# A change to a kernel

A Trainium2 kernel in Tile for eight cores. Each change is traced through the code before it is run; then its result is given, and at the end why.

## The inputs

From the reference program:

~~~python
D_MODEL = 1024
BATCH = 1
SEQ = 512
DEPTH = 1
CHUNK = 64
PLE_DIM = 256
SG_BLOCK = 128
SG_GROUPS = 4
SG_WIDTH = 512
SG_GROUP_CH = SG_WIDTH // SG_GROUPS
SB_HEADS = 8
SB_HEAD_DIM = 64
SB_WIDTH = SB_HEADS * SB_HEAD_DIM
SB_QBLOCK = 128
IN_SIZES = (SG_WIDTH, SG_WIDTH, SB_WIDTH, SB_WIDTH, SB_WIDTH, D_MODEL, D_MODEL)
IN_PROJ_WIDTH = 2 * SG_WIDTH + 3 * SB_WIDTH + 2 * D_MODEL
IN_SPLITS = (SG_WIDTH, 2 * SG_WIDTH, 2 * SG_WIDTH + SB_WIDTH, 2 * SG_WIDTH + 2 * SB_WIDTH,
             2 * SG_WIDTH + 3 * SB_WIDTH, 2 * SG_WIDTH + 3 * SB_WIDTH + D_MODEL)
N_EXPERTS = 64
N_GROUPS = 8
TOPK_GROUPS = 4
TOP_K = 8
EXPERT_FF = 256
SHARED_FF = 256
ROUTED_SCALE = 2.5
MOE_BLOCK = 128
LN_EPS = 1e-5
DEEPNORM_ALPHA = (2.0 * DEPTH) ** 0.25
DEEPNORM_BETA = (8.0 * DEPTH) ** -0.25
kernel_name = "hybrid_sgmlp_stickbreak_moe_deepnorm"
_drawn_inputs = setup_float32
def setup_float32(seed: int = 0) -> dict:
    key = jax.random.key(0)
    ks = jax.random.split(key, 26)
    L = DEPTH
    D = D_MODEL
    def nrm(k, shape, scale):
        return jax.random.normal(k, shape, jnp.float32) * scale
    return {
        "x": nrm(ks[0], (BATCH, SEQ, D), 1.0),
        "p": nrm(ks[1], (DEPTH, BATCH, SEQ, PLE_DIM), 1.0),
        "ln_in_g": 1.0 + nrm(ks[2], (D,), 0.02),
        "ln_in_b": nrm(ks[3], (D,), 0.02),
        "w_in": nrm(ks[4], (L, D, IN_PROJ_WIDTH), D ** -0.5),
        "sg_ln_g": 1.0 + nrm(ks[5], (L, SG_WIDTH), 0.02),
        "sg_ln_b": nrm(ks[6], (L, SG_WIDTH), 0.02),
        "sg_w_s": nrm(ks[7], (L, SG_GROUPS, SG_BLOCK, SG_BLOCK), SG_BLOCK ** -0.5),
        "sg_b_s": 1.0 + nrm(ks[8], (L, SG_GROUPS, SG_BLOCK), 0.1),
        "w_branch_a": nrm(ks[9], (L, SG_WIDTH, D), SG_WIDTH ** -0.5),
        "w_branch_b": nrm(ks[10], (L, SB_WIDTH, D), SB_WIDTH ** -0.5),
        "w_out": nrm(ks[11], (L, D, D), D ** -0.5 * DEEPNORM_BETA),
        "ln1_g": 1.0 + nrm(ks[12], (L, D), 0.02),
        "ln1_b": nrm(ks[13], (L, D), 0.02),
        "router_w": nrm(ks[14], (L, D, N_EXPERTS), D ** -0.5),
        "router_bias": nrm(ks[15], (L, N_EXPERTS), 0.01),
        "moe_w_gate": nrm(ks[16], (L, N_EXPERTS, D, EXPERT_FF), D ** -0.5),
        "moe_w_up": nrm(ks[17], (L, N_EXPERTS, D, EXPERT_FF), D ** -0.5),
        "moe_w_down": nrm(ks[18], (L, N_EXPERTS, EXPERT_FF, D), EXPERT_FF ** -0.5 * DEEPNORM_BETA),
        "sh_w_gate": nrm(ks[19], (L, D, SHARED_FF), D ** -0.5),
        "sh_w_up": nrm(ks[20], (L, D, SHARED_FF), D ** -0.5),
        "sh_w_down": nrm(ks[21], (L, SHARED_FF, D), SHARED_FF ** -0.5 * DEEPNORM_BETA),
        "ple_w_proj": nrm(ks[22], (L, PLE_DIM, D), PLE_DIM ** -0.5 * DEEPNORM_BETA),
        "ple_w_gate": nrm(ks[23], (L, D, D), D ** -0.5),
        "ln2_g": 1.0 + nrm(ks[24], (L, D), 0.02),
        "ln2_b": nrm(ks[25], (L, D), 0.02),
    }
def setup_float32(seed=0):
    import zlib
    import numpy as np
    out = dict(_drawn_inputs(seed))
    spreads = {}
    factors = {'sg_ln_g': 3.49, 'sg_ln_b': 3.434, 'ln2_g': 2.854, 'ln2_b': 2.807}
    for name, (base, spread) in spreads.items():
        noise = np.random.default_rng([zlib.crc32(name.encode()), seed]).standard_normal(out[name].shape)
        drawn = base * np.exp(spread * noise) if base else spread * noise
        out[name] = __import__('jax').numpy.asarray(drawn.astype(out[name].dtype))
    for name, factor in factors.items():
        out[name] = (out[name] * factor).astype(out[name].dtype)
    return out
def setup_inputs():
    return {k: jnp.asarray(v).astype(jnp.bfloat16) for k, v in setup_float32(0).items()}
~~~

## The kernel

This version passes the check below.

~~~python
import numpy as np
import concourse.bass as bass
from concourse import mybir
BF = mybir.dt.bfloat16
HF = mybir.dt.float16
F32 = mybir.dt.float32
I32 = mybir.dt.int32
AF = mybir.ActivationFunctionType
ALU = mybir.AluOpType
AX = ("core_a", "core_b", "hbm")
G8 = [list(range(8))]
ALPHA = 2.0 ** 0.25
EPS = 1e-5
CAP = 112
def input_shard_spec():
    return {
        "x": (None, AX, None),
        "p": (None, None, AX, None),
        "sg_ln_g": (None, AX),
        "sg_ln_b": (None, AX),
        "sg_w_s": (None, ("core_a", "core_b"), None, None),
        "sg_b_s": (None, ("core_a", "core_b"), None),
        "moe_w_gate": (None, AX, None, None),
        "moe_w_up": (None, AX, None, None),
        "moe_w_down": (None, AX, None, None),
    }
def _consts():
    i = np.arange(128)
    c16 = np.zeros((128, 640), np.float16)
    c16[:, 0:128] = np.eye(128)
    c16[:, 128:256] = np.where((127 - i)[None, :] >= i[:, None], -30000.0, 0.0)
    c16[:, 256:384] = i[None, :] + 1
    c16[:, 384:512] = i[:, None] < i[None, :]
    c16[:, 512:640] = 1.0
    c32 = np.zeros((128, 132), np.float32)
    c32[:, 0:128] = 0.5 * ((i[:, None] % 64) == (i[None, :] % 64))
    c32[:, 129] = EPS
    c32[:, 130] = 512 + i
    c32[:, 131] = -(512 + i)
    tok = np.zeros((128, 4, 2), np.float16)
    tok[:, :, 0] = np.arange(4)[None, :] * 128 + i[:, None]
    tok[:, :, 1] = 1.0
    par = np.zeros((8, 128), np.float32)
    for r in range(8):
        par[r, (r % 2) * 64:(r % 2) * 64 + 64] = 2.5
    sel = np.repeat(np.eye(4, dtype=np.float16), 64, axis=1)
    return c16, c32, tok.reshape(128, 8), par, sel
def kernel(tc, ins, outs):
    nc = tc.nc
    sync, act, pool, dve, pe = nc.sync, nc.scalar, nc.gpsimd, nc.vector, nc.tensor
    pid = sync.partition_id()
    d16, d32, dtok, dpar, dsel = (nc.inline_tensor(a, name=n) for a, n in zip(_consts(), ("cst16", "cst32", "csttok", "cstpar", "cstsel")))
    with tc.sbuf_pool(name="s", bufs=1) as sp, tc.sbuf_pool(name="wk", bufs=2) as wk, \
            tc.psum_pool(name="ps", bufs=8) as pp, tc.tile_pool(name="dr", bufs=1, space=bass.MemoryType.DRAM) as dr, \
            tc.manual_schedule():
        SYNC = mybir.DependencyInfo(mybir.DependencyClass.Sync, mybir.DependencyReason.DATA)
        big, gates, short = [], [], []
        def ld(out, in_, depth=3):
            d = sync.dma_start(out=out, in_=in_)
            if depth and short:
                depth = 4
            if depth and len(big) >= depth:
                tc.add_manual_dep(d.ins, big[-depth].ins.name, SYNC, reason="pace")
            while gates:
                tc.add_manual_dep(d.ins, gates.pop().ins.name, SYNC, reason="gate")
            if depth:
                big.append(d)
            return d
        def ps(name, shape=(128, 512), dt=F32):
            return pp.tile(list(shape), dt, tag="b", name=name)
        def warm(func):
            act.activation(scr[:, 1:2], scr[:, 0:1], func)
        def row(ap):
            return ap.rearrange("(a d) -> a d", a=1)
        def spread(vec, v, n, name):
            t = ps(name)
            for h in range(2):
                pe.matmul(t[h * 64:(h + 1) * 64], vsel[0:n, v * 64:(v + 1) * 64], vec[0:n, h * 512:(h + 1) * 512], start=True, stop=True)
            return t
        xs = sp.tile([128, 512], BF, tag="ob", name="xs")
        x0 = ins["x"][0]
        sync.dma_start(out=xs[0:64], in_=x0[:, 0:512])
        sync.dma_start(out=xs[64:128], in_=x0[:, 512:1024])
        wab = sp.tile([128, 8, 1024], BF, tag="wab", name="wab")
        wa = ins["w_branch_a"][0].rearrange("(r p) c -> p r c", p=64)
        ld(wab[0:64, 0:2], wa[:, 0:2])
        c32 = sp.tile([128, 132], F32, name="c32")
        act.dma_start(out=c32[:], in_=d32[:, :])
        vin = sp.tile([2, 1024], BF, name="vin")
        act.dma_start(out=vin[0:1], in_=row(ins["ln_in_g"]))
        act.dma_start(out=vin[1:2], in_=row(ins["ln_in_b"]))
        act.dma_start(out=wab[0:64, 2:4], in_=wa[:, 2:4])
        vsel = sp.tile([4, 256], HF, name="vsel")
        pool.dma_start(out=vsel[:], in_=dsel[:, :])
        c16 = sp.tile([128, 640], HF, name="c16")
        pool.dma_start(out=c16[:], in_=d16[:, :])
        w1 = sp.tile([128, 8, 320], BF, tag="wde6", name="w1")
        win = ins["w_in"][0].rearrange("(k p) c -> p k c", p=128)
        for j, sec in ((1, 2), (2, 3), (3, 1), (4, 4), (0, 0)):
            ld(w1[:, :, j * 64:(j + 1) * 64], win[:, :, bass.ds(pid * 64 + sec * 512, 64)], depth=4)
        wgt = sp.tile([128, 8, 256], BF, tag="wde7", name="wgt")
        ld(wgt[:], win[:, :, bass.ds(pid * 256 + 2560, 256)])
        ident = c16[:, 0:128]
        mneg = c16[:, 128:256]
        iota1 = c16[:, 256:256 + CAP]
        pair = c32[:, 0:128]
        nhalf = sp.tile([128, 4], F32, name="nhalf")
        pool.memset(nhalf[:], -0.5)
        hz = sp.tile([128, 512], BF, name="hz")
        pool.memset(hz[:], 0.0)
        scr = sp.tile([1, 2], F32, name="scr")
        pool.memset(scr[:], 0.0)
        scr2 = sp.tile([1, 2], F32, name="scr2")
        ones = sp.tile([1, 64], BF, name="ones")
        pool.memset(ones[:], 1.0)
        PT = [None] + [sp.tile([128, 513], F32, tag=f"PT{i}", name=f"PT{i}") for i in range(1, 4)]
        for i in range(1, 4):
            pool.memset(PT[i][:, 0:1], 1.0)
        vln = sp.tile([4, 1024], BF, name="vln")
        for i, nm in enumerate(("ln1_g", "ln1_b", "ln2_g", "ln2_b")):
            pool.dma_start(out=vln[i:i + 1], in_=row(ins[nm][0]))
        idb = sp.tile([128, 128], BF, name="idb")
        def heat(n, w=512, after=None):
            h = ps("heat")
            if after is not None:
                hw = wk.tile([128, 2], BF, tag="lnd", name="hw")
                dve.tensor_copy(hw[:], after)
                pe.matmul(h[0:2, 0:w], hw[:], hz[:, 0:w], start=True, stop=True)
            for i in range(n):
                pe.matmul(h[:, 0:w], hz[:, 0:128], hz[:, 0:w], start=True, stop=True)
        def layer_norm(src, g, b, out, tag, stats=None):
            if stats is None:
                st = wk.tile([128, 6], F32, tag="st", name=f"st_{tag}")
                dve.bn_stats(out=st[:], in_=src)
                stats = st[:]
            mv = wk.tile([128, 2], F32, tag="mv", name=f"mv_{tag}")
            dve.bn_aggr(out=mv[:], in_=stats)
            pm = ps(f"pm_{tag}", (128, 2))
            pe.matmul(pm[:], pair, c32[:, 128:130], start=True, stop=False)
            pe.matmul(pm[:], pair, mv[:], start=False, stop=True)
            if g is None:
                g = spread(vin, 0, 2, "ging")
                b = spread(vin, 1, 2, "ginb")
            d = wk.tile([128, 1], F32, tag="lnd", name=f"d_{tag}")
            dve.tensor_tensor(out=d[:], in0=mv[:, 0:1], in1=pm[:, 0:1], op=ALU.subtract)
            v = wk.tile([128, 1], F32, tag="lnv", name=f"v_{tag}")
            dve.scalar_tensor_tensor(out=v[:], in0=d[:], scalar=d[:], in1=pm[:, 1:2], op0=ALU.mult, op1=ALU.add)
            rs = wk.tile([128, 1], F32, tag="lnr", name=f"rs_{tag}")
            pool.tensor_tensor(out=rs[:], in0=v[:], in1=nhalf[:, 0:1], op=ALU.pow)
            xg = sp.tile([128, 513], F32, tag="PT2", name=f"xg_{tag}")[:, 0:512] if tag != "in" else wk.tile([128, 512], F32, tag="X", name="xg_in")
            for c, t in enumerate(src if isinstance(src, list) else [src]):
                cs = slice(c * 256, (c + 1) * 256) if isinstance(src, list) else slice(0, 512)
                dve.scalar_tensor_tensor(out=xg[:, cs], in0=t[:, 0:cs.stop - cs.start], scalar=pm[:, 0:1], in1=g[:, cs], op0=ALU.subtract, op1=ALU.mult)
            for c in (out if isinstance(out, list) else [out]):
                dve.scalar_tensor_tensor(out=c[0], in0=xg[:, c[1]], scalar=rs[:], in1=b[:, c[1]], op0=ALU.mult, op1=ALU.add)
        warm(AF.Sigmoid)
        xh = sp.tile([128, 512], HF, name="xh")
        layer_norm(xs[:], None, None, (xh[:], slice(0, 512)), "in")
        hTo = sp.tile([128, 8, 64], HF, name="hTo")
        pts = [ps(f"ptx{i}", (128, 2, 2, 64), HF) for i in range(2)]
        for j in range(4):
            pe.transpose(pts[j // 2][:, j % 2].rearrange("p a b -> p (a b)"), xh[:, j * 128:(j + 1) * 128], ident)
        hv = hTo[:].rearrange("p (h i j) t -> p i j h t", h=2, i=2)
        act.copy(hv[:, 0], pts[0][:])
        gates.append(dve.tensor_copy(hv[:, 1], pts[1][:]))
        heat(9)
        dve.tensor_copy(idb[:], ident)
        hT = sp.tile([128, 8, 8, 64], HF, tag="wgu7", name="hT")
        with tc.collective(replica_groups=G8, shared_outs=[hT[:]], sems=1) as cc:
            (s,) = cc.sems
            inc = cc.remote_dma_broadcast_einops(hT[:].rearrange("p r k t -> p r (k t)"), hTo[:].rearrange("p k t -> p (k t)"), remote_sem=s, repeat="R p f -> S p R f")
            cc.wait_inc(s, inc, acquire=[hT[:]])
        qp = ps("qp", (128, 8, 64))
        kp = ps("kp", (128, 8, 64))
        for k in range(8):
            mm = pe.matmul(qp[0:64], w1[:, k, 64:128], hT[:, :, k], start=k == 0, stop=k == 7)
            pe.matmul(kp[64:128], w1[:, k, 128:192], hT[:, :, k], start=k == 0, stop=k == 7)
        wsr = sp.tile([128, 128], BF, tag="iot", name="wsr")
        ld(wsr[:], ins["sg_w_s"][0, 0], 0)
        bsr = sp.tile([1, 128], BF, name="bsr")
        ld(bsr[:], ins["sg_b_s"][0], 0)
        wb = ins["w_branch_b"][0].rearrange("(r p) c -> p r c", p=64)
        sgb = sp.tile([128, 2, 64], BF, name="sgb")
        ld(sgb[:, 0], ins["sg_ln_g"][0].partition_broadcast(128), 0)
        ld(wab[64:128, 0:4], wb[:, 0:4])
        ld(sgb[:, 1], ins["sg_ln_b"][0].partition_broadcast(128), 0)
        wo = sp.tile([128, 8, 1024], BF, tag="wo", name="wo")
        wov = ins["w_out"][0].rearrange("(k p) c -> p k c", p=128)
        ctok = sp.tile([128, 8], HF, name="ctok")
        par = sp.tile([128, 1], F32, name="par")
        wgu, wde = {}, {}
        def load_expert(e, part=(0, 1, 2)):
            if 0 in part:
                wgu[e] = sp.tile([128, 2, 8, 256], BF, tag=f"wgu{e}", name=f"wgu{e}")
                ld(wgu[e][:, 0], ins["moe_w_gate"][0, e].rearrange("(k p) c -> p k c", p=128))
            if 1 in part:
                ld(wgu[e][:, 1], ins["moe_w_up"][0, e].rearrange("(k p) c -> p k c", p=128))
            if 2 in part:
                wde[e] = sp.tile([128, 2, 1024], BF, tag=f"wde{e}", name=f"wde{e}")
                ld(wde[e][:], ins["moe_w_down"][0, e].rearrange("(k p) c -> p k c", p=128))
        qT = sp.tile([64, 512], HF, tag="qT", name="qT")
        kT = sp.tile([64, 512], HF, tag="kT", name="kT")
        act.copy(qT[:], qp[0:64].rearrange("p a b -> p (a b)"))
        dve.tensor_copy(kT[:], kp[64:128].rearrange("p a b -> p (a b)"))
        tv = ps("tv", (128, 4, 128))
        def tvmm(n):
            for k in range(8):
                for h in range(2):
                    pe.matmul(tv[h * 64:(h + 1) * 64, n], hT[:, 2 * n + h, k], w1[:, k, 192:320], start=k == 0, stop=k == 7)
        gms, tps = {}, {}
        aTa = sp.tile([128, 4, 512], HF, tag="aTa", name="aTa")
        def zmm(i):
            w = 128 * (i + 1)
            z = ps(f"z{i}")
            pe.matmul(z[:, 0:w], qT[:, i * 128:(i + 1) * 128], kT[:, w - 1::-1], start=True, stop=False)
            pe.matmul(z[:, 0:128], ident, mneg, start=False, stop=True)
            gm = wk.tile([128, 512 if i > 1 else 256], F32, tag="X" if i > 1 else "gm", name=f"gm{i}")
            act.activation(gm[:, 0:w], z[:, 0:w], AF.Sigmoid, scale=-0.125)
            gms[i] = gm
        aas = {}
        def stick(i):
            w = 128 * (i + 1)
            gm = gms[i]
            if i == 0:
                PT[0] = sp.tile([128, 513], F32, tag="PT0", name="PT0")
                dve.memset(PT[0][:, 0:1], 1.0)
            dve.tensor_tensor_scan(out=PT[i][:, 1:w + 1], data0=gm[:, 0:w], data1=gm[:, 0:w], initial=1.0, op0=ALU.mult, op1=ALU.bypass)
            aa = wk.tile([128, 512], HF, tag="hs", name=f"aa{i}")
            dve.tensor_tensor(out=aa[:, w - 1::-1], in0=PT[i][:, 0:w], in1=PT[i][:, 1:w + 1], op=ALU.subtract)
            aas[i] = aa
        def aflip(i):
            tp = ps(f"tp{i}", (128, 4, 128), HF)
            for j in range(i + 1):
                pe.transpose(tp[:, j], aas[i][:, j * 128:(j + 1) * 128], ident)
            act.copy(aTa[:, 0:i + 1, i * 128:(i + 1) * 128], tp[:, 0:i + 1])
        heat(1)
        for i in (3, 2, 1, 0):
            zmm(i)
        for n in range(4):
            tvmm(n)
        warm(AF.Gelu_apprx_tanh)
        vg = sp.tile([128, 4, 64], F32, tag="rT", name="vg")
        act.activation(vg[:], tv[:, :, 0:64], AF.Gelu_apprx_tanh)
        vr = sp.tile([128, 4, 64], HF, tag="idB", name="vr")
        act.copy(vr[:], tv[:, :, 64:128])
        stick(3)
        aflip(3)
        uT = ps("uT", (128, 8, 64))
        for k in range(8):
            pe.matmul(uT[0:64], w1[:, k, 0:64], hT[:, :, k], start=k == 0, stop=k == 7)
        ug = sp.tile([64, 512], HF, name="ug")
        act.activation(ug[:], uT[0:64].rearrange("p a b -> p (a b)"), AF.Gelu_apprx_tanh)
        gs = wk.tile([128, 2, 512], HF, tag="XT", name="gs", bufs=3)
        gps = {}
        def gmm(j, ks=range(8)):
            if 0 in ks:
                gps[j] = ps(f"gp{j}", (128, 8, 64))
            gp = gps[j]
            for k in ks:
                pe.matmul(gp[:], wgt[:, k, j * 128:(j + 1) * 128], hT[:, :, k], start=k == 0, stop=k == 7)
            if 7 in ks:
                act.activation(gs[:, j], gp[:].rearrange("p a b -> p (a b)"), AF.Tanh, scale=0.5)
        stick(2)
        aflip(2)
        sst = sp.tile([128, 4, 6], F32, name="sst")
        for n in range(4):
            bn = dve.bn_stats(out=sst[:, n], in_=vg[:, n])
        ld(wab[0:64, 4:8], wa[:, 4:8])
        ld(wab[64:128, 4:8], wb[:, 4:8])
        for k in range(0, 6, 2):
            if k == 2:
                gates.append(bn)
            ld(wo[:, k:k + 2], wov[:, k:k + 2])
            if k == 0:
                rw = sp.tile([128, 8, 64], BF, name="rw")
                rwv = ins["router_w"][0].rearrange("(h q j) c -> q h j c", h=2, j=4)
                rbias = sp.tile([128, 64], BF, name="rbias")
                ld(rw[:, 0:4], rwv[:, 0], 0)
                ld(rbias[:], ins["router_bias"][0].partition_broadcast(128), 0)
                ld(ctok[:], dtok[:, :], 0)
                ld(par[:], dpar[bass.ds(pid, 1), :].rearrange("a p -> p a"), 0)
        sall = sp.tile([128, 8, 24], F32, name="sall")
        with tc.collective(replica_groups=G8, shared_outs=[sall[:]], sems=1) as cc:
            (s,) = cc.sems
            inc = cc.remote_dma_broadcast_einops(sall[:], sst[:].rearrange("p a b -> p (a b)"), remote_sem=s, repeat="R p f -> S p R f")
            cc.wait_inc(s, inc, acquire=[sall[:]])
        stick(1)
        aflip(1)
        gmm(0)
        stick(0)
        aflip(0)
        ld(rw[:, 4:8], rwv[:, 1])
        ld(wo[:, 6:8], wov[:, 6:8])
        load_expert(0, (0,))
        w0u = ins["moe_w_up"][0, 0].rearrange("(k p) c -> p k c", p=128)
        ld(wgu[0][:, 1, 0:4], w0u[:, 0:4], 0)
        gall = wk.tile([128, 8, 2, 64], HF, tag="Y", name="gall")
        wT = sp.tile([128, 128], BF, tag="idA", name="wT")
        dve.memset(wsr[0:64, 64:128], 0.0)
        wtp = ps("wtp", (128, 128), BF)
        pe.transpose(wtp[:], wsr[:], idb[:])
        yb = ps("yb")
        for j in range(4):
            pe.matmul(yb[64:128, j * 128:512], vr[:, j], aTa[:, j, j * 128:512], start=j == 0, stop=j == 3)
        yT = sp.tile([128, 512], HF, name="yT")
        act.copy(wT[:], wtp[:])
        act.copy(yT[64:128], yb[64:128])
        smv = sp.tile([128, 4, 2], F32, name="smv")
        for n in range(4):
            dve.bn_aggr(out=smv[:, n], in_=sall[:, :, n * 6:(n + 1) * 6])
        srs = sp.tile([128, 4], F32, name="srs")
        dve.tensor_scalar(out=srs[:], in0=smv[:, :, 1], scalar1=EPS, scalar2=None, op0=ALU.add)
        srs2 = sp.tile([128, 4], F32, name="srs2")
        pool.tensor_tensor(out=srs2[:], in0=srs[:], in1=nhalf[:], op=ALU.pow)
        dve.tensor_scalar(out=gs[:, 0], in0=gs[:, 0], scalar1=0.5, scalar2=0.5, op0=ALU.mult, op1=ALU.add)
        vn = sp.tile([128, 4, 64], F32, tag="h1T", name="vn")
        for n in range(4):
            dve.tensor_scalar(out=vn[:, n], in0=vg[:, n], scalar1=smv[:, n, 0:1], scalar2=srs2[:, n:n + 1], op0=ALU.subtract, op1=ALU.mult)
        dve.tensor_tensor(out=vn[:], in0=vn[:], in1=sgb[:, 0:1, :].broadcast_to([128, 4, 64]), op=ALU.mult)
        vnh = sp.tile([128, 4, 64], HF, name="vnh")
        dve.tensor_tensor(out=vnh[:], in0=vn[:], in1=sgb[:, 1:2, :].broadcast_to([128, 4, 64]), op=ALU.add)
        gmm(1, range(4))
        sT = ps("sT")
        pe.matmul(sT[0:64].rearrange("p (n i) -> p n i", n=4), ones[:], bsr[:].unsqueeze(1).broadcast_to([1, 4, 128]), start=True, stop=False, skip_group_check=True)
        for n in range(4):
            pe.matmul(sT[0:64, n * 128:(n + 1) * 128], vnh[:, n], wT[:], start=False, stop=True, skip_group_check=True)
        yti = dve.tensor_tensor(out=yT[0:64], in0=ug[:], in1=sT[0:64], op=ALU.mult)
        yall = sp.tile([128, 8, 64], HF, name="yall")
        with tc.collective(replica_groups=G8, shared_outs=[yall[:], gall[:]], sems=2) as cc:
            inc = cc.remote_dma_broadcast_einops(yall[:], yT[:], remote_sem=cc.sems[0], rearrange="R p (S t) -> S p R t")
            gates.append(yti)
            ld(wgu[0][:, 1, 4:7], w0u[:, 4:7], 0)
            gmm(1, range(4, 8))
            warm(AF.Sigmoid)
            gsi = dve.tensor_scalar(out=gs[:, 1], in0=gs[:, 1], scalar1=0.5, scalar2=0.5, op0=ALU.mult, op1=ALU.add)
            heat(6)
            inc = cc.remote_dma_broadcast_einops(gall[:], gs[:], remote_sem=cc.sems[1], rearrange="R p b (S t) -> S p R b t")
            cc.wait_inc(cc.sems[0], inc, acquire=[yall[:]])
            cc.wait_inc(cc.sems[1], inc, acquire=[gall[:]])
        gates.append(gsi)
        ld(wgu[0][:, 1, 7:8], w0u[:, 7:8], 0)
        load_expert(0, (2,))
        load_expert(1)
        load_expert(2, (0,))
        w2u = ins["moe_w_up"][0, 2].rearrange("(k p) c -> p k c", p=128)
        w2d = ins["moe_w_down"][0, 2].rearrange("(k p) c -> p k c", p=128)
        ld(wgu[2][:, 1, 0:5], w2u[:, 0:5], 0)
        h1d = dr.tile([640, 1024], HF, name="h1d")
        h1c = dr.tile([512, 1024], HF, name="h1c")
        wx = sp.tile([128, 4, 2, 8], F32, name="wx")
        cx = tc.collective(replica_groups=G8, shared_outs=[h1d[0:512, :], wx[:]], sems=2)
        cc = cx.__enter__()
        mT = sp.tile([128, 8, 64], HF, name="mT")
        for g in range(2):
            pa = ps(f"pa{g}", (128, 4, 64))
            pb = ps(f"pb{g}", (128, 4, 64))
            for mt in range(4):
                for r in range(8):
                    cs = slice((g * 4 + mt) * 128, (g * 4 + mt + 1) * 128)
                    mm = pe.matmul(pa[:, mt], wab[0:64, r, cs], yall[0:64, r], start=r == 0, stop=r == 7)
                    pe.matmul(pb[:, mt], wab[64:128, r, cs], yall[64:128, r], start=r == 0, stop=r == 7)
            gr = slice(g * 4, g * 4 + 4)
            ma = wk.tile([128, 4, 64], F32, tag="gm", name=f"ma{g}")
            mb = wk.tile([128, 4, 64], F32, tag="gm", name=f"mb{g}")
            dve.tensor_tensor(out=ma[:], in0=pa[:], in1=gall[:, 2 * g:2 * g + 2].rearrange("p r b t -> p (r b) t"), op=ALU.mult)
            dve.tensor_tensor(out=mb[:], in0=pb[:], in1=gall[:, 4 + 2 * g:6 + 2 * g].rearrange("p r b t -> p (r b) t"), op=ALU.mult)
            dve.tensor_tensor(out=mT[:, gr], in0=ma[:], in1=mb[:], op=ALU.add)
        heat(2)
        g1 = spread(vln, 0, 4, "g1")
        b1 = spread(vln, 1, 4, "b1")
        t1 = sp.tile([128, 513], F32, tag="PT3", name="t1")[:, 0:512]
        st1 = sp.tile([128, 2, 6], F32, name="st1")
        for c in range(2):
            cs = slice(c * 256, (c + 1) * 256)
            po = ps(f"po{c}", (128, 256))
            for mt in range(8):
                for h in range(2):
                    pe.matmul(po[h * 64:(h + 1) * 64], mT[:, mt], wo[:, mt, h * 512 + c * 256:h * 512 + (c + 1) * 256], start=mt == 0, stop=mt == 7)
            dve.scalar_tensor_tensor(out=t1[:, cs], in0=xh[:, cs], scalar=ALPHA, in1=po[:], op0=ALU.mult, op1=ALU.add)
            dve.bn_stats(out=st1[:, c], in_=t1[:, cs])
        h1h = sp.tile([128, 512], HF, name="h1h")
        layer_norm(t1[:], g1, b1, [(h1h[:, c * 256:(c + 1) * 256], slice(c * 256, (c + 1) * 256)) for c in range(2)], "l1", stats=st1[:])
        inc1 = cc.remote_dma_broadcast_einops(h1d[0:512, :], h1h[:], remote_sem=cc.sems[0], repeat="R (h t) f -> S (R t) (h f)", sizes={"h": 2})
        sent = pool.memset(scr2[:], 0.0)
        gates.append(sent)
        wde[2] = sp.tile([128, 2, 1024], BF, tag="wde2", name="wde2")
        ld(wgu[2][:, 1, 5:8], w2u[:, 5:8], 0)
        ld(wde[2][:, 0], w2d[:, 0], 0)
        ld(wde[2][:, 1, 0:512], w2d[:, 1, 0:512], 0)
        heat(7)
        h1T = sp.tile([128, 4, 2, 64], HF, tag="h1T", name="h1T")
        for i in range(2):
            pt1 = ps(f"pt1{i}", (128, 2, 2, 64), HF)
            for j in range(2):
                pe.transpose(pt1[:, j].rearrange("p a b -> p (a b)"), h1h[:, 2 * i + j::4], ident)
            (dve.tensor_copy if i else act.copy)(h1T[:, 2 * i:2 * i + 2], pt1[:])
        lg = ps("lg", (128, 64))
        for k in (0, 1, 4, 5, 2, 3, 6, 7):
            for h in range(2):
                mm = pe.matmul(lg[h * 64:(h + 1) * 64], h1T[:, k % 4, k // 4], rw[:, k], start=k == 0, stop=k == 7)
        heat(18)
        sc = sp.tile([128, 64], F32, name="sc")
        act.activation(sc[:], lg[:], AF.Sigmoid)
        warm(AF.Silu)
        sel = sp.tile([128, 8, 8], F32, name="sel")
        dve.tensor_tensor(out=sel[:].rearrange("p g e -> p (g e)"), in0=sc[:], in1=rbias[:], op=ALU.add)
        gt = sp.tile([128, 8, 8], F32, name="gt")
        for g in range(8):
            dve.max(out=gt[:, g], in_=sel[:, g])
        gsum = sp.tile([128, 8], F32, name="gsum")
        dve.tensor_tensor(out=gsum[:], in0=gt[:, :, 0], in1=gt[:, :, 1], op=ALU.add)
        gtop = sp.tile([128, 8], F32, name="gtop")
        dve.max(out=gtop[:], in_=gsum[:])
        gng = sp.tile([128, 8], F32, name="gng")
        dve.tensor_scalar(out=gng[:], in0=gsum[:], scalar1=gtop[:, 3:4], scalar2=-1e30, op0=ALU.is_lt, op1=ALU.mult)
        ms = sp.tile([128, 8, 8], F32, name="ms")
        dve.tensor_tensor(out=ms[:], in0=sel[:], in1=gng[:].unsqueeze(2).broadcast_to([128, 8, 8]), op=ALU.add)
        etop = sp.tile([128, 8], F32, name="etop")
        dve.max(out=etop[:], in_=ms[:].rearrange("p g e -> p (g e)"))
        wsel = sp.tile([128, 64], F32, name="wsel")
        wsum = sp.tile([128, 1], F32, name="wsum")
        dve.scalar_tensor_tensor(out=wsel[:], in0=ms[:].rearrange("p g e -> p (g e)"), scalar=etop[:, 7:8], in1=sc[:], op0=ALU.is_ge, op1=ALU.mult, accum_out=wsum[:])
        wrec = sp.tile([128, 1], F32, name="wrec")
        wri = dve.reciprocal(out=wrec[:], in_=wsum[:])
        wr = sp.tile([128, 8, 8], F32, name="wr")
        dve.tensor_scalar(out=wr[:].rearrange("p g e -> p (g e)"), in0=wsel[:], scalar1=wrec[:], scalar2=par[:], op0=ALU.mult, op1=ALU.mult)
        inc = cc.remote_dma_broadcast_einops(wx[:].rearrange("p a b e -> p (a b) e"), wr[:], remote_sem=cc.sems[1], rearrange="R p S e -> S p R e")
        sent = pool.memset(scr2[:], 0.0)
        cc.wait_inc(cc.sems[1], inc, acquire=[wx[:]])
        cc.wait_inc(cc.sems[0], inc1, acquire=[h1d[0:512, :]])
        cx.__exit__(None, None, None)
        gates.append(wri)
        ld(wde[2][:, 1, 512:1024], w2d[:, 1, 512:1024], 0)
        load_expert(3, (0, 1))
        tw = sp.tile([128, 4, 8, 3], HF, name="tw")
        dve.tensor_copy(tw[:, :, :, 0:2], ctok[:].rearrange("p (c two) -> p c two", c=4).unsqueeze(2).broadcast_to([128, 4, 8, 2]))
        w2 = sp.tile([128, 4, 8], F32, name="w2")
        dve.tensor_tensor(out=w2[:], in0=wx[:, :, 0], in1=wx[:, :, 1], op=ALU.add)
        mk = sp.tile([128, 4, 8], HF, name="mk")
        dve.tensor_scalar(out=mk[:], in0=w2[:], scalar1=0.0, scalar2=None, op0=ALU.is_gt)
        dve.tensor_copy(tw[:, :, :, 2], w2[:])
        pos = ps("pos", (128, 4, 8))
        pe.matmul(pos[:], c16[:, 384:512], mk[:], start=True, stop=False, skip_group_check=True)
        for sft in range(1, 4):
            pe.matmul(pos[:, sft:4], c16[:, 512:640], mk[:, 0:4 - sft], start=False, stop=sft == 3, skip_group_check=True)
        cnt = ps("cnt", (128, 8))
        for c in range(4):
            pe.matmul(cnt[:], c16[:, 512:640], mk[:, c], start=c == 0, stop=c == 3)
        posm = sp.tile([128, 4, 8], F32, name="posm")
        dve.scalar_tensor_tensor(out=posm[:], in0=pos[:], scalar=1.0, in1=mk[:], op0=ALU.add, op1=ALU.mult)
        Xb = sp.tile([CAP, 8, 1024], HF, tag="wab", name="Xb")
        gi = sp.tile([CAP, 8], I32, name="gi")
        ipc = sp.tile([CAP, 8, 3], F32, name="ipc")
        gl, ips, Ps = [], {}, {}
        def onehot(e, slots=iota1):
            P = wk.tile([128, 4, CAP], HF, tag="P", name=f"P{e}", bufs=3)
            for c in range(4):
                dve.tensor_scalar(out=P[:, c], in0=slots, scalar1=posm[:, c, e:e + 1], scalar2=None, op0=ALU.is_equal)
            Ps[e] = P
        def idx(e):
            ips[e] = ps(f"ip{e}", (CAP, 3))
            for c in range(4):
                pe.matmul(ips[e][:], Ps[e][:, c], tw[:, c, e], start=c == 0, stop=c == 3)
        def gath(e, src=None):
            gl.append(dve.tensor_copy(gi[:, e:e + 1], ips[e][:, 0:1]))
            pool.indirect_dma_start(out=Xb[:, e], out_offset=None, in_=(h1d if src is None else src)[0:512, :], in_offset=bass.IndirectOffsetOnAxis(ap=gi[:, e:e + 1], axis=0))
            act.copy(ipc[:, e], ips[e][:])
        XTs = {}
        def xt(e):
            XT = wk.tile([128, 8, CAP], HF, tag="XT", name=f"XT{e}", bufs=3)
            for i in range(2):
                xtp = ps(f"xtp{e}_{i}", (128, 4, CAP), HF)
                for k in range(4):
                    pe.transpose(xtp[:, k], Xb[:, e, (i * 4 + k) * 128:(i * 4 + k + 1) * 128], ident[0:CAP, 0:CAP])
                (dve.tensor_copy if i else act.copy)(XT[:, i * 4:i * 4 + 4], xtp[:])
            XTs[e] = XT
        hhs = {}
        Ys = {}
        gus = {}
        def gu_(e, part=(0, 1, 2, 3)):
            if 0 in part:
                gus[e] = ps(f"gu{e}", (128, 4, CAP))
            gu = gus[e]
            for f in part:
                w = wgu[e][:, f // 2]
                for k in range(8):
                    pe.matmul(gu[:, f], w[:, k, (f % 2) * 128:(f % 2 + 1) * 128], XTs[e][:, k], start=k == 0, stop=k == 7)
            if 3 in part:
                hs = wk.tile([128, 2, CAP], F32, tag="hs", name=f"hs{e}")
                act.activation(hs[:], gu[:, 0:2], AF.Silu)
                hh = wk.tile([128, 2, CAP], BF, tag="hh", name=f"hh{e}")
                dve.tensor_tensor(out=hh[:], in0=hs[:], in1=gu[:, 2:4], op=ALU.mult)
                hhs[e] = hh
        onehot(0)
        heat(2)
        idx(0)
        gath(0)
        heat(2)
        onehot(1)
        idx(1)
        heat(2)
        wde[3] = sp.tile([128, 2, 1024], BF, tag="wde3", name="wde3")
        w3d = ins["moe_w_down"][0, 3].rearrange("(k p) (c f) -> p k c f", p=128, c=2)
        def ld3(q, g):
            if g is not None:
                gates.append(gl[g])
            ld(wde[3][:, q // 2, (q % 2) * 512:(q % 2 + 1) * 512], w3d[:, q // 2, q % 2])
        for e in range(2, 8):
            if e == 7:
                gath(e - 1)
            onehot(e)
            if e == 7:
                gu_(0, (0, 1))
            idx(e)
            if e < 7:
                gath(e - 1)
            if e < 6:
                heat(2)
            if e == 6:
                xt(0)
            if e == 2:
                cmax = sp.tile([1, 8], F32, name="cmax")
                dve.max(out=cmax[:], in_=cnt[0:1])
                cmi = sp.tile([1, 1], I32, name="cmi")
                dve.tensor_copy(cmi[:], cmax[:, 0:1])
            if e == 5:
                for q in range(3):
                    ld3(q, (None, 1, 2)[q])
                over = nc.values_load(cmi[0:1, 0:1], engines=[mybir.EngineType.Activation, mybir.EngineType.SP], min_val=0, max_val=512)
                with tc.If(over > CAP):
                    act.dma_start(out=h1c[:, :], in_=h1d[0:512, :])
        ld3(3, 4)
        def down(e, tag="Y"):
            hh = hhs[e]
            Y = wk.tile([CAP, 1024], HF, tag=tag, name=f"Y{e}")
            for n in range(2):
                yp = ps(f"yp{e}_{n}", (CAP, 512))
                for f in range(2):
                    pe.matmul(yp[:], hh[:, f], wde[e][:, f, n * 512:(n + 1) * 512], start=f == 0, stop=f == 1)
                if n == 0:
                    act.activation(Y[:, 0:512], yp[:], AF.Copy, scale=ipc[:, e, 2:3])
                else:
                    dve.tensor_scalar(out=Y[:, 512:1024], in0=yp[:], scalar1=ipc[:, e, 2:3], scalar2=None, op0=ALU.mult)
            Ys[e, tag] = Y
        def scat(e, tag="Y"):
            Y = Ys[e, tag]
            return pool.indirect_dma_start(out=h1d[:, :], out_offset=bass.IndirectOffsetOnAxis(ap=si[:, e:e + 1], axis=0), in_=Y[:], in_offset=None, compute_op=ALU.add)
        dt_ = sp.tile([CAP, 8], F32, name="dt")
        si = sp.tile([CAP, 8], I32, name="si")
        def rows(a, b):
            dve.tensor_scalar(out=dt_[:, a:b], in0=ipc[:, a:b, 1], scalar1=c32[0:CAP, 131:132], scalar2=c32[0:CAP, 130:131], op0=ALU.mult, op1=ALU.add)
            dve.tensor_tensor(out=si[:, a:b], in0=dt_[:, a:b], in1=ipc[:, a:b, 0], op=ALU.add)
        gath(7)
        allg = pool.memset(scr2[:], 0.0)
        rows(0, 8)
        short.append(True)
        for e in range(4, 8):
            wgu[e] = sp.tile([128, 2, 8, 256], BF, tag=f"wgu{e}", name=f"wgu{e}")
            for n, t in enumerate(("gate", "up")):
                for k, k2 in ((0, 2), (2, 4), (4, 8)) if e == 4 and n == 0 else ((0, 4), (4, 8)):
                    if e == 4 and n == 0 and k < 4:
                        gates.append(allg if k else gl[7])
                    ld(wgu[e][:, n, k:k2], ins[f"moe_w_{t}"][0, e].rearrange("(k p) c -> p k c", p=128)[:, k:k2])
            wde[e] = sp.tile([128, 2, 1024], BF, tag=f"wde{e}", name=f"wde{e}")
            for k in range(2):
                ld(wde[e][:, k], ins["moe_w_down"][0, e].rearrange("(k p) c -> p k c", p=128)[:, k])
        shg = sp.tile([128, 2, 8, 256], BF, name="shg")
        for h in range(2):
            ld(shg[:, 0, h * 4:h * 4 + 4], ins["sh_w_gate"][0].rearrange("(h q j) c -> q h j c", h=2, j=4)[:, h])
        for h in range(2):
            ld(shg[:, 1, h * 4:h * 4 + 4], ins["sh_w_up"][0].rearrange("(h q j) c -> q h j c", h=2, j=4)[:, h])
        shd = sp.tile([128, 2, 1024], BF, name="shd")
        for k in range(2):
            ld(shd[:, k], ins["sh_w_down"][0].rearrange("(k p) c -> p k c", p=128)[:, k])
        wpg = sp.tile([128, 8, 1024], BF, tag="wo", name="wpg")
        wpgv = ins["ple_w_gate"][0].rearrange("(k p) c -> p k c", p=128)
        pin = sp.tile([64, 256], BF, name="pin")
        for k in (0, 1, 4):
            ld(wpg[:, k:k + 1], wpgv[:, k:k + 1])
        gu_(0, (2, 3))
        xt(1)
        for e in range(8):
            down(e)
            if e < 7:
                scat(e)
                gu_(e + 1)
            if e + 2 < 8:
                xt(e + 2)
        heat(14)
        most = nc.values_load(cmi[0:1, 0:1], min_val=0, max_val=512)
        with tc.If(most > CAP):
            gi, ipc, dt_, si7, si = (sp.tile(list(t.shape), t.dtype, name=n) if n else t for t, n in ((gi, "gi2"), (ipc, "ipc2"), (dt_, "dt2"), (si, None), (si, "si2")))
            iot = sp.tile([128, CAP], HF, tag="iot", name="iot")
            dve.tensor_copy(iot[:], iota1)
            with tc.For_i(0, 4, 1):
                dve.tensor_scalar(out=iot[:], in0=iot[:], scalar1=float(CAP), scalar2=None, op0=ALU.add)
                for e in range(8):
                    onehot(e, iot[:])
                    idx(e)
                    gath(e, h1c)
                rows(0, 8)
                for e in range(8):
                    xt(e)
                    gu_(e)
                    down(e, "X")
                    scat(e, "X")
        si = si7
        parts = [sp.tile([128, 8, 256], HF, tag=("aTa", "part1")[c], name=f"part{c}") for c in range(2)]
        accv = h1d[0:512, :].rearrange("n (h c f) -> c n h f", h=2, c=2)
        with tc.collective(replica_groups=G8, shared_outs=[o[:] for o in parts], sems=2) as cc:
            ld(wpg[:, 5:6], wpgv[:, 5:6])
            ld(pin[:], ins["p"][0, 0], 0)
            scat(7)
            gates.append(pool.memset(scr2[:], 0.0))
            ld(wpg[:, 2:3], wpgv[:, 2:3])
            ld(wpg[:, 3:4, 0:512], wpgv[:, 3:4, 0:512])
            for c in range(2):
                inc = cc.remote_dma_broadcast_einops(parts[c][:], accv[c], remote_sem=cc.sems[c], rearrange="R (S t) h f -> S (h t) R f")
            sent = pool.memset(scr2[:], 0.0)
            for c in range(2):
                cc.wait_inc(cc.sems[c], inc, acquire=[parts[c][:]])
        gates.append(sent)
        ld(wpg[:, 3:4, 512:1024], wpgv[:, 3:4, 512:1024], 0)
        ld(wpg[:, 6:8], wpgv[:, 6:8], 0)
        wpp = sp.tile([128, 2, 1024], BF, tag="wde4", name="wpp")
        for c in range(2):
            for k in range(2):
                ld(wpp[:, k].rearrange("p (h c f) -> c p h f", h=2, c=2)[c], ins["ple_w_proj"][0].rearrange("(k p) (h c f) -> c k p h f", p=128, h=2, c=2)[c, k], 0)
        shp = ps("shp", (128, 4, 64))
        for f in range(4):
            for k in range(8):
                pe.matmul(shp[:, f], shg[:, f // 2, k, (f % 2) * 128:(f % 2 + 1) * 128], h1T[:, k % 4, k // 4], start=k == 0, stop=k == 7)
        shs = sp.tile([128, 2, 64], F32, name="shs")
        act.activation(shs[:], shp[:, 0:2], AF.Silu)
        shh = sp.tile([128, 2, 64], BF, name="shh")
        dve.tensor_tensor(out=shh[:], in0=shs[:], in1=shp[:, 2:4], op=ALU.mult)
        warm(AF.Sigmoid)
        ha = sp.tile([128, 513], F32, tag="PT1", name="ha")[:, 0:512].rearrange("p (j h t) -> p j h t", j=4, h=2)
        pt2 = ps("pt2", (128, 4, 2, 64), HF)
        for j in range(4):
            pe.transpose(pt2[:, j].rearrange("p a b -> p (a b)"), h1h[:, j * 128:(j + 1) * 128], ident)
        dve.tensor_scalar(out=ha[:], in0=pt2[:], scalar1=ALPHA - 8.0, scalar2=None, op0=ALU.mult)
        g2p = spread(vln, 2, 4, "g2p")
        b2p = spread(vln, 3, 4, "b2p")
        g2 = sp.tile([128, 512], BF, tag="qT", name="g2")
        b2 = sp.tile([128, 512], BF, tag="kT", name="b2")
        act.copy(g2[:], g2p[:])
        act.copy(b2[:], b2p[:])
        ptp = ps("ptp", (128, 2, 64), BF)
        for k in range(2):
            pe.transpose(ptp[:, k], pin[:, k * 128:(k + 1) * 128], idb[0:64, 0:64])
        pT = sp.tile([128, 2, 64], BF, name="pT")
        dve.tensor_copy(pT[:], ptp[:])
        rTp = [ps(f"rTp{h}", (128, 4, 64)) for h in range(2)]
        for k in range(8):
            for f in range(2):
                pe.matmul(rTp[k // 4][:, k % 4], shd[:, f, k * 128:(k + 1) * 128], shh[:, f], start=k % 4 == f == 0, stop=False, skip_group_check=True)
        heat(9)
        rT = sp.tile([128, 8, 64], HF, tag="rT", name="rT")
        pg = [ps(f"pg{c}", (128, 256)) for c in range(2)]
        def rsum(c):
            for jj in range(2):
                for r in range(8):
                    for h in range(2):
                        pe.matmul(rTp[h][:, 2 * c + jj], parts[c][h * 64:(h + 1) * 64, r, jj * 128:(jj + 1) * 128], ident[h * 64:(h + 1) * 64, h * 64:(h + 1) * 64], start=False, stop=r == 7, skip_group_check=True)
            for h in range(2):
                dve.tensor_tensor(out=rT[:, h * 4 + 2 * c:h * 4 + 2 * c + 2], in0=ha[:, 2 * c:2 * c + 2, h], in1=rTp[h][:, 2 * c:2 * c + 2], op=ALU.add)
        rp = [ps(f"rp{c}", (128, 256)) for c in range(2)]
        def rsum2(c):
            for jj in range(2):
                for h in range(2):
                    pe.matmul(rp[c][h * 64:(h + 1) * 64, jj * 128:(jj + 1) * 128], rT[:, h * 4 + 2 * c + jj], ident, start=jj == 0, stop=False, skip_group_check=True)
        def pgmm(ks, c, first, last_):
            for k in ks:
                for h in range(2):
                    pe.matmul(pg[c][h * 64:(h + 1) * 64], rT[:, k], wpg[:, k, h * 512 + c * 256:h * 512 + (c + 1) * 256], start=first and k == ks[0], stop=last_ and k == ks[-1], skip_group_check=True)
        rsum(0)
        heat(1)
        rsum(1)
        for ks in ((0, 1), (4, 5), (2, 3)):
            for c in range(2):
                pgmm(ks, c, ks[0] == 0, False)
        rsum2(0)
        rsum2(1)
        heat(2)
        ppj = [ps(f"ppj{c}", (128, 256)) for c in range(2)]
        sg = sp.tile([128, 513], F32, tag="PT1", name="sg")[:, 0:512]
        gm_ = sp.tile([128, 1026], HF, tag="PT3", name="gm_")
        st2 = sp.tile([128, 2, 6], F32, name="st2")
        for c in range(2):
            cs = slice(c * 256, (c + 1) * 256)
            pgmm((6, 7), c, False, True)
            act.activation(sg[:, cs], pg[c][:], AF.Sigmoid)
        for c in range(2):
            cs = slice(c * 256, (c + 1) * 256)
            for k in range(2):
                for h in range(2):
                    pe.matmul(ppj[c][h * 64:(h + 1) * 64], pT[:, k], wpp[:, k, h * 512 + c * 256:h * 512 + (c + 1) * 256], start=k == 0, stop=k == 1)
            dve.tensor_tensor(out=gm_[:, cs], in0=sg[:, cs], in1=ppj[c][:], op=ALU.mult)
        for c in range(2):
            pe.matmul(rp[c][:], ident, gm_[:, c * 256:(c + 1) * 256], start=False, stop=True, skip_group_check=True)
            dve.bn_stats(out=st2[:, c], in_=rp[c][:])
        ob = sp.tile([128, 512], BF, tag="ob", name="ob")
        layer_norm(rp, g2, b2, [(ob[:, c * 256:(c + 1) * 256], slice(c * 256, (c + 1) * 256)) for c in range(2)], "l2", stats=st2[:])
        oalls = [sp.tile([128, 8, 256], BF, tag=("wde0", "wde1")[c], name=f"oall{c}") for c in range(2)]
        with tc.collective(replica_groups=G8, shared_outs=[o[:] for o in oalls], sems=2) as cc:
            for c in range(2):
                inc = cc.remote_dma_broadcast_einops(oalls[c][:], ob[:, c * 256:(c + 1) * 256], remote_sem=cc.sems[c], repeat="R p f -> S p R f")
            for c in range(2):
                cc.wait_inc(cc.sems[c], inc, acquire=[oalls[c][:]])
        ov = outs[0][0].rearrange("(r t) (h c f) -> c h t r f", r=8, h=2, c=2)
        for c in range(2):
            for h in range(2):
                sync.dma_start(out=ov[c, h], in_=oalls[c][h * 64:(h + 1) * 64])
~~~

## The check

Each version is built for the chip and then run in the instruction-level simulator with its race detector on. The run must end, and the outputs must be finite and agree with the reference within bounds. A version can fail by a data race, a semaphore race, a deadlock, NaN or inf, wrong values, a read of memory that it has not written, or a refusal by the build. The simulator fills memory that was never written with NaN and refuses most reads of bytes that still belong to an earlier tile. Tile gives a tile its slot at its first write; tiles of one tag take their slots in the order in which the code first writes them, while other ready work may be reordered; a deadlock over slots is found when the kernel is built. The race detector takes semaphore waits and drains, with what follows from them, as order. Queue order serves between TensorE's matmuls and transposes, except in the row-tile case below; on another engine it does not order a compute instruction's write after an earlier compute instruction's read, whatever the distance. It also counts as data races, when nothing orders them, two engines on one PSUM bank and 32-partition quadrant, reads included; two matmuls from different row tiles of one tiling mode into one bank and quadrant; and two Pool instructions in which different Q7 cores both read or both write the same 16 partitions, the cores being counted from each operand's start partition. A wait on an engine's compute instruction covers its earlier compute instructions. Most reads of SBUF or PSUM bytes last written under another tensor's name are refused, padding included.

## Change 1, to the kernel above

~~~diff
--- before.py
+++ after.py
@@ -586,6 +586,31 @@
                 gu_(e + 1)
             if e + 2 < 8:
                 xt(e + 2)
+        shp = ps("shp", (128, 4, 64))
+        for f in range(4):
+            for k in range(8):
+                pe.matmul(shp[:, f], shg[:, f // 2, k, (f % 2) * 128:(f % 2 + 1) * 128], h1T[:, k % 4, k // 4], start=k == 0, stop=k == 7)
+        shs = sp.tile([128, 2, 64], F32, name="shs")
+        act.activation(shs[:], shp[:, 0:2], AF.Silu)
+        shh = sp.tile([128, 2, 64], BF, name="shh")
+        dve.tensor_tensor(out=shh[:], in0=shs[:], in1=shp[:, 2:4], op=ALU.mult)
+        warm(AF.Sigmoid)
+        ha = sp.tile([128, 513], F32, tag="PT1", name="ha")[:, 0:512].rearrange("p (j h t) -> p j h t", j=4, h=2)
+        pt2 = ps("pt2", (128, 4, 2, 64), HF)
+        for j in range(4):
+            pe.transpose(pt2[:, j].rearrange("p a b -> p (a b)"), h1h[:, j * 128:(j + 1) * 128], ident)
+        dve.tensor_scalar(out=ha[:], in0=pt2[:], scalar1=ALPHA - 8.0, scalar2=None, op0=ALU.mult)
+        g2p = spread(vln, 2, 4, "g2p")
+        b2p = spread(vln, 3, 4, "b2p")
+        g2 = sp.tile([128, 512], BF, tag="qT", name="g2")
+        b2 = sp.tile([128, 512], BF, tag="kT", name="b2")
+        act.copy(g2[:], g2p[:])
+        act.copy(b2[:], b2p[:])
+        ptp = ps("ptp", (128, 2, 64), BF)
+        for k in range(2):
+            pe.transpose(ptp[:, k], pin[:, k * 128:(k + 1) * 128], idb[0:64, 0:64])
+        pT = sp.tile([128, 2, 64], BF, name="pT")
+        dve.tensor_copy(pT[:], ptp[:])
         heat(14)
         most = nc.values_load(cmi[0:1, 0:1], min_val=0, max_val=512)
         with tc.If(most > CAP):
@@ -626,36 +651,11 @@
         for c in range(2):
             for k in range(2):
                 ld(wpp[:, k].rearrange("p (h c f) -> c p h f", h=2, c=2)[c], ins["ple_w_proj"][0].rearrange("(k p) (h c f) -> c k p h f", p=128, h=2, c=2)[c, k], 0)
-        shp = ps("shp", (128, 4, 64))
-        for f in range(4):
-            for k in range(8):
-                pe.matmul(shp[:, f], shg[:, f // 2, k, (f % 2) * 128:(f % 2 + 1) * 128], h1T[:, k % 4, k // 4], start=k == 0, stop=k == 7)
-        shs = sp.tile([128, 2, 64], F32, name="shs")
-        act.activation(shs[:], shp[:, 0:2], AF.Silu)
-        shh = sp.tile([128, 2, 64], BF, name="shh")
-        dve.tensor_tensor(out=shh[:], in0=shs[:], in1=shp[:, 2:4], op=ALU.mult)
-        warm(AF.Sigmoid)
-        ha = sp.tile([128, 513], F32, tag="PT1", name="ha")[:, 0:512].rearrange("p (j h t) -> p j h t", j=4, h=2)
-        pt2 = ps("pt2", (128, 4, 2, 64), HF)
-        for j in range(4):
-            pe.transpose(pt2[:, j].rearrange("p a b -> p (a b)"), h1h[:, j * 128:(j + 1) * 128], ident)
-        dve.tensor_scalar(out=ha[:], in0=pt2[:], scalar1=ALPHA - 8.0, scalar2=None, op0=ALU.mult)
-        g2p = spread(vln, 2, 4, "g2p")
-        b2p = spread(vln, 3, 4, "b2p")
-        g2 = sp.tile([128, 512], BF, tag="qT", name="g2")
-        b2 = sp.tile([128, 512], BF, tag="kT", name="b2")
-        act.copy(g2[:], g2p[:])
-        act.copy(b2[:], b2p[:])
-        ptp = ps("ptp", (128, 2, 64), BF)
-        for k in range(2):
-            pe.transpose(ptp[:, k], pin[:, k * 128:(k + 1) * 128], idb[0:64, 0:64])
-        pT = sp.tile([128, 2, 64], BF, name="pT")
-        dve.tensor_copy(pT[:], ptp[:])
         rTp = [ps(f"rTp{h}", (128, 4, 64)) for h in range(2)]
         for k in range(8):
             for f in range(2):
                 pe.matmul(rTp[k // 4][:, k % 4], shd[:, f, k * 128:(k + 1) * 128], shh[:, f], start=k % 4 == f == 0, stop=False, skip_group_check=True)
-        heat(9)
+        heat(2)
         rT = sp.tile([128, 8, 64], HF, tag="rT", name="rT")
         pg = [ps(f"pg{c}", (128, 256)) for c in range(2)]
         def rsum(c):
~~~

### Trace

1. The diff, hunk by hunk.
 - Hunk 1 inserts a block after the `for e in range(8)` expert loop and before `heat(14)` and `tc.If(most > CAP)`. It holds `shp`, `shs`, `shh`, `warm(AF.Sigmoid)`, `ha` (tag PT1), `pt2`, `g2p`/`b2p`, `g2`/`b2` (tags qT, kT), `ptp` and `pT`. PSUM tiles use tag "b", 8 slots.
 - Hunk 2 removes the same block from after the `wpp` loads, and turns `heat(9)` into `heat(2)` after the `rTp` matmuls.

2. Shared-expert part. Do `shg` and `h1T` have writers before the new place? `ld(shg[:, 0, h * 4:h * 4 + 4], ...)` and the matching `shg[:, 1, ...]` loads, h = 0 and 1, stand before `gu_(0, (2, 3))`, so all of k = 0..7 is filled in code order before the first `pe.matmul(shp[:, f], ...)`. `h1T` is written by the two copies before the router. First trip f=0, k=0 reads `shg[:, 0, 0, 0:128]` and `h1T[:, 0, 0]`; middle trip f=2, k=3 reads `shg[:, 1, 3, 0:128]` and `h1T[:, 3, 0]`; last trip f=3, k=7 reads `shg[:, 1, 7, 128:256]` and `h1T[:, 3, 1]`. All lie in range. The output is [128, 4, 64] fp32, 1 KiB in one bank. The groups run one after another on disjoint columns, so a later start clears bits but not finished data.

3. Slots taken early. `ha` takes PT1. `PT[1]` was last read in `stick(1)`, and the next PT1 tile is `sg`, first written far later, so the order of first writes stays PT1, ha, sg. `g2` and `b2` follow `qT` and `kT`, whose last readers are the `zmm` matmuls. Can the overflow branch want one of these tags? It takes gi2, ipc2, dt2, si2, iot, and wk tags P, XT, hs, hh, X. None coincide, so no slot cycle appears here.

4. PSUM rotation. `shp`, `pt2`, `g2p`, `b2p`, `ptp` are five tag-b tiles with readers directly after them: Silu and multiply, `ha`, two `act.copy`, and `dve.tensor_copy(pT[:], ptp[:])`. Each can be released before later tiles need it, and Tile orders the engines on a bank. `spread(vln, ...)` reads `vln` and `vsel`, both loaded near the start. Column halves at output partitions 0 and 64 touch separate quadrants.

5. Engine legality. The second multiply reads `shs` from SBUF and `shp` from PSUM, so only one tensor input is PSUM, which the Trainium skill's PSUM page permits. The copies use ACT and DVE, not Pool. `idb` is written by `dve.tensor_copy(idb[:], ident)` early on.

6. The `pin` operand. Who writes it before `pe.transpose(ptp[:, k], pin[:, k * 128:(k + 1) * 128], idb[0:64, 0:64])`? The line `pin = sp.tile([64, 256], BF, name="pin")` precedes the expert loop, but it only declares the tile. After it comes `for k in (0, 1, 4): ld(wpg[:, k:k + 1], ...)`, which writes `wpg` alone. The sole write is `ld(pin[:], ins["p"][0, 0], 0)`, inside the `parts` collective, below `tc.If(most > CAP)`.

7. Order at that place. Before the change the collective came first, then the transposes: load, then read. Now k=0 reads `pin[:, 0:128]` and k=1 reads `pin[:, 128:256]` while no earlier line has written any of the 64 x 256 elements. Could dependency tracking make the transposes wait for the later DMA? Dependencies come from accesses traced so far; at the transposes no write exists, and the later load can only become a write after this read. Slots are given at first write too, so the tile has no written contents behind it at this read. If execution gets that far, its bytes are unwritten or another tile's.

8. Remaining places. `heat(2)` only drops seven dummy matmuls on `hz`, whose result nothing reads. `pT` and `shh` are consumed later in the `ppj` and `rTp` matmuls, still after their writers. The removed block carried no explicit semaphore wait or gate. `warm(AF.Sigmoid)` writes `scr[:, 1:2]` from the memset `scr[:, 0:1]`, which is harmless ahead of the branch.

9. Weighing. The `pin` read before its only write holds on every schedule and on every core, independent of whether the overflow branch runs. Nothing in steps 2 to 5 and 8 fails earlier. NaN flowing through `pT` would be a later consequence, and a build refusal over a tile without contents is the nearest alternative label. The forecast is a failure as a read of memory never written.

Verdict before the run: it reads memory that it has not written, or goes out of bounds (chance of passing: 3 in 100).

### Result

The version produced NaN or inf.

~~~text
concourse.bass_interp.WorkerFailure: Worker process crashed during simulation: 1 (exit code 1), 2 (exit code 1), 3 (exit code 1), 4 (exit code 1), 5 (exit code 1), 6 (exit code 1), 7 (exit code 1), 8 (exit code 1)
Worker 1 raised bass_rust.NonfiniteError: ptp_1580 has 16384 nan elements, 100%
(The other workers' errors are in this exception's `raised`, and on stderr.)
~~~

## Trying a fix

Step 6 found it: the transposes read `pin` before its only load. The message's `ptp_1580` holds 128 x 2 x 64 = 16384 elements, 100% NaN from unwritten bytes. The repair must place that load first; hoisting it keeps the transposes ahead of the branch, as the change intends.

~~~diff
--- before.py
+++ after.py
@@ -578,4 +578,5 @@
         for k in (0, 1, 4):
             ld(wpg[:, k:k + 1], wpgv[:, k:k + 1])
+        ld(pin[:], ins["p"][0, 0], 0)
         gu_(0, (2, 3))
         xt(1)
@@ -635,5 +636,4 @@
         with tc.collective(replica_groups=G8, shared_outs=[o[:] for o in parts], sems=2) as cc:
             ld(wpg[:, 5:6], wpgv[:, 5:6])
-            ld(pin[:], ins["p"][0, 0], 0)
             scat(7)
             gates.append(pool.memset(scr2[:], 0.0))
~~~

With the load traced first, Tile makes both transposes wait for it, and all 64 x 256 elements are written. Its depth of 0 leaves `big` unchanged, `gates` is empty at both places, and `pin` has its own tag, so no new space or slot is needed. The other moved operands have earlier writers. A remaining risk is a fault around the overflow branch that the NaN stopped the run from reaching; it looks small. Chance of passing: 90 in 100.

The patched version passed the check.

The run confirms that the moved block passes once `ld(pin[:], ins["p"][0, 0], 0)` stands before the transposes; the patched version was not run on a chip. The patch cures the fault and keeps the whole change. It gives up only the load's old place inside the `parts` collective. Both hunks ran together, so neither is proven alone, and the pass does not show that the overflow branch was entered.

## Why change 1 failed

The rule comes from the code's order: in straight code, outside loops, Tile by itself makes a read wait for a write only if that write is traced before it, so the later load here is ordered behind the read. Before the change, the block stood below `ld(pin[:], ins["p"][0, 0], 0)`, and that protected the transposes.

The harm does not hang on the simulator's fill: on a chip, too, nothing would have put `p` under `pin` before the read (not run).

The trace in hindsight. Steps 6 and 7 decided it and hold. Step 9 has the right cause but the wrong label: it forecasts "a failure as a read of memory never written" and calls NaN through `pT` "a later consequence", while the run reported NaN already in `ptp`, from which `pT` is copied.

The build went through, which settles step 9's doubt about a refusal there. The NaN speaks for never-written bytes in step 7's "unwritten or another tile's".

The patched version passed with only the load moved, so the other moved operands and the early slots of steps 2 to 5, and the shorter `heat(2)` of step 8, hid no second fault that the check meets.

To carry over. When a block is moved earlier, find for each operand the line that writes it, not the line that declares it, and check that the write still precedes the read; here `pin` was declared above the new place but loaded below it.
